# A change to a kernel

A Trainium2 kernel in Tile for eight cores. Each change is traced through the code before it is run; then its result is given, and at the end why.

## The inputs

From the reference program:

~~~python
D_MODEL = 2048
BATCH = 1
SEQ = 256
DEPTH = 1
SB_HEADS = 8
SB_HEAD_DIM = 128
SB_WIDTH = SB_HEADS * SB_HEAD_DIM
Q_BLOCK = 128
S5_WIDTH = 1024
S5_GROUP = 16
S5_GROUPS = S5_WIDTH // S5_GROUP
S5_STATE = 64
ML_HEADS = 4
ML_HEAD_DIM = 256
ML_WIDTH = ML_HEADS * ML_HEAD_DIM
ML_CHUNK = 64
ML_CONV = 4
N_GROUPS = 4
EXPERTS_PER_GROUP = 8
N_EXPERTS = N_GROUPS * EXPERTS_PER_GROUP
TOP_K = 2
EXPERT_FF = 256
EPS = 1e-6
IN_SIZES = (SB_WIDTH, SB_WIDTH, SB_WIDTH,
            S5_WIDTH,
            ML_WIDTH, ML_WIDTH, ML_WIDTH, ML_WIDTH,
            ML_HEADS, ML_HEADS,
            D_MODEL, D_MODEL, D_MODEL)
IN_COLS = sum(IN_SIZES)
kernel_name = "hybrid_sb_s5_mlstm_hmoe_adaln"
~~~

The reference program's inputs, by name, type and shape, before any split over the cores:

~~~text
x: bfloat16 [1, 256, 2048]
c: bfloat16 [1, 2048]
norm_mix_g: bfloat16 [1, 2048]
norm_moe_g: bfloat16 [1, 2048]
final_g: bfloat16 [2048]
w_ada: bfloat16 [1, 2048, 12288]
b_ada: bfloat16 [1, 12288]
w_in: bfloat16 [1, 2048, 14344]
ml_conv: bfloat16 [1, 4, 2048]
ml_i_bias: bfloat16 [1, 4]
ml_f_bias: bfloat16 [1, 4]
s5_lam_re: bfloat16 [1, 64, 64]
s5_lam_im: bfloat16 [1, 64, 64]
s5_log_dt: bfloat16 [1, 64]
s5_b_re: bfloat16 [1, 64, 64, 16]
s5_b_im: bfloat16 [1, 64, 64, 16]
s5_c_re: bfloat16 [1, 64, 16, 64]
s5_c_im: bfloat16 [1, 64, 16, 64]
s5_d: bfloat16 [1, 1024]
s5_w_glu: bfloat16 [1, 1024, 1024]
p_sb: bfloat16 [1, 1024, 2048]
p_s5: bfloat16 [1, 1024, 2048]
p_ml: bfloat16 [1, 1024, 2048]
w_out: bfloat16 [1, 2048, 2048]
moe_w_group: bfloat16 [1, 2048, 4]
moe_b_group: bfloat16 [1, 4]
moe_w_router: bfloat16 [1, 2048, 32]
moe_b_router: bfloat16 [1, 32]
moe_w1: bfloat16 [1, 32, 2048, 256]
moe_w3: bfloat16 [1, 32, 2048, 256]
moe_w2: bfloat16 [1, 32, 256, 2048]
~~~

## The kernel

This version passes the check below. Parts that the changes do not touch are left out, as marked.

~~~python
import numpy as np
import ml_dtypes
from concourse import mybir
import concourse.bass as bass
from concourse.replica_groups import get_cc_xor_peer_info
BF = mybir.dt.bfloat16
F32 = mybir.dt.float32
F16 = mybir.dt.float16
ACT = mybir.ActivationFunctionType
OP = mybir.AluOpType
AX = mybir.AxisListType
MAGIC = 12582912.0
TWO_PI = 6.283185307179586
D = 2048
EPS = 1e-6
CAP = 32
DBG = None
C8 = ("core_a", "core_b", "hbm")
GROUPS = [list(range(8))]
O_Q, O_K, O_V, O_U = 0, 1024, 2048, 3072
O_MQ, O_MK, O_MV, O_MO = 4096, 5120, 6144, 7168
O_IF, O_G = 8192, 8200
def input_shard_spec():
    return {
        "s5_lam_re": (None, C8, None),
# ... lines 26 to 45 left out
def kernel(tc, ins, outs):
    nc = tc.nc
    out = outs[0]
    V, S, P, T = nc.vector, nc.scalar, nc.gpsimd, nc.tensor
    SYNC = mybir.DependencyInfo(mybir.DependencyClass.Sync, mybir.DependencyReason.DATA)
    pid = nc.partition_id()
# ... lines 52 to 59 left out
    p_ = np.arange(128)
    i_ = np.arange(256)
    cb = np.zeros((128, 1192), np.float32)
    cb[:, 0:128] = np.eye(128)
    cb[:, 128:384] = i_[None, :] >= p_[:, None]
    cb[:, 384:512] = i_[None, :128] >= p_[:, None]
    cb[:, 512:640] = i_[None, :128] > p_[:, None]
    cb[:, 640:768] = i_[None, :128] <= p_[:, None]
    cb[:, 768:1024] = np.where(i_[None, :] > p_[:, None], 0.0, -1e30)
    cb[:, 1024:1152] = np.where(i_[None, :128] > p_[:, None], 0.0, -1e30)
    cb[:, 1152:1160] = (p_[:, None] // 16) == np.arange(8)[None, :]
    for i in range(4):
        cb[:, 1160 + i * 8:1168 + i * 8] = (2 * i + p_[:, None] // 64) == np.arange(8)[None, :]
# ... lines 73 to 75 left out
    INFLIGHT = 1100000
    def wload(dst, src, eng=None):
# ... lines 78 to 82 left out
        for old, bytes_ in reversed(bulk):
            out_ += bytes_
            if out_ > INFLIGHT:
                tc.add_manual_dep(d.ins, old.ins.name, SYNC, reason="throttle")
                break
        for g in gates:
            tc.add_manual_dep(d.ins, g.ins.name, SYNC, reason="gate")
        gates.clear()
        bulk.append((d, size))
        return d
    def wsplit(t, src, n, parts=4):
        for h_ in range(parts):
            a, b = h_ * n // parts, (h_ + 1) * n // parts
            wload(t[:, a:b], src[:, a:b])
    import contextlib
    es = contextlib.ExitStack()
    with es:
        es.enter_context(tc.manual_schedule())
        cpool = es.enter_context(tc.sbuf_pool(name="const", bufs=1))
# ... lines 102 to 105 left out
        def ps(shape=(128, 512), dt=F32, name="ps"):
            return psum.tile(list(shape), dt, name=name, tag="ps")
        def wunit(name):
            return wpool.tile([128, 16, 256], BF, name=name, tag="w8")
        ones_bf = cpool.tile([128, 256], BF, name="ones_bf")
        P.memset(ones_bf[:], 1.0)
        blob = cpool.tile([128, 1192], BF, name="blob")
        id_bf, cmask, ustr, negm = blob[:, 0:128], blob[:, 128:512], blob[:, 512:640], blob[:, 768:1152]
        mC, mB = blob[:, 1152:1160], blob[:, 1160:1192].rearrange("p (a b) -> p a b", a=4)
        neg_half = cpool.tile([128, 4], F32, name="neg_half")
        P.memset(neg_half[:], -0.5)
        vB = cpool.tile([64, 128], BF, name="vB")
        P.memset(vB[:], 0.0)
        ones_f = cpool.tile([128, 256], F32, name="ones_f")
        P.memset(ones_f[:], 1.0)
        id_f = cpool.tile([128, 128], F32, name="id_f")
        P.affine_select(out=id_f[:], in_=ones_f[:, 0:128], pattern=[[-1, 128]], compare_op=OP.is_equal, fill=0.0, base=0, channel_multiplier=1)
        iot = epool.tile([128, 256], F32, name="iot")
        P.iota(iot[:], pattern=[[1, 256]], base=0, channel_multiplier=0, allow_small_or_imprecise_dtypes=True)
        xq = epool.tile([128, 2, 260], F16, name="xq")
        P.memset(xq[:, :, 0:4], 0.0)
        cst = cpool.tile([16, 128], BF, name="cst")
# ... lines 128 to 130 left out
        vA = cpool.tile([24, 128], BF, name="vA")
        nc.scalar.dma_start(out=vA[0:16, :], in_=ins["norm_mix_g"][0, :].rearrange("(k q) -> k q", q=128))
        nc.scalar.dma_start(out=vA[16:24, :], in_=bada[0:4, bass.ds(pid * 2, 2), :])
        xs_ = epool.tile([128, 2, D], BF, name="x", tag="A8")
        for tt in range(2):
# ... lines 136 to 144 left out
        ldt = cpool.tile([4, 2], BF, name="ldt")
        nc.gpsimd.dma_start(out=ldt[:], in_=ins["s5_log_dt"][0, :].rearrange("(i g) -> i g", g=2))
        nc.gpsimd.dma_start(out=vB[32:40, :], in_=ins["ml_conv"][0].rearrange("j (b q) -> j b q", q=128)[:, bass.ds(par * 8 + head * 2, 2), :])
        bnat = [cpool.tile([128, 4, 16], BF, name="bre"), cpool.tile([128, 4, 16], BF, name="bim")]
        cnat = [cpool.tile([128, 64], BF, name="cre"), cpool.tile([128, 64], BF, name="cim")]
# ... lines 150 to 153 left out
        ss1 = cpool.tile([128, 2], F32, name="ss1")
        xnT = cpool.tile([128, 16, 256], F16, name="xnT", tag="X8")
        S.activation(xnT[:, 0:8, :].rearrange("p a b -> p (a b)"), xs_[:, 0, :], ACT.Square, accum_out=ss1[:, 0:1])
        V.scalar_tensor_tensor(xnT[:, 8:16, :].rearrange("p a b -> p (a b)"), xs_[:, 1, :], 1.0, xs_[:, 1, :], OP.mult, OP.mult, accum_out=ss1[:, 1:2])
        id_h = cpool.tile([128, 128], F16, name="id_h")
# ... lines 159 to 161 left out
        cact = cpool.tile([128, 16], F16, name="cact")
        S.activation(cact[:], cps[:, 0:16], ACT.Silu)
        T.transpose(cps[:, 64:88], vA[:], id_bf[0:24, 0:24])
        vecA = cpool.tile([128, 24], F32, name="vecA")
        V.tensor_copy(vecA[:], cps[:, 64:88])
        e1o = cpool.tile([128, 8, 4], F32, name="e1o")
        e2o = cpool.tile([128, 8, 256], F16, name="e2o", tag="E2O")
        y_2 = cpool.tile([128, 2, 8, 256], F16, name="y_2", tag="YA")
        y_sb, y_s5 = y_2[:, 0], y_2[:, 1]
        y_ml = cpool.tile([128, 8, 256], F16, name="y_ml")
        e4t = cpool.tile([128, 2, 8, 256], F16, name="e4o")
        e4o = [e4t[:, 0], e4t[:, 1]]
        e4s = cpool.tile([128, 8, 2], F32, name="e4s")
        xA = cpool.tile([128, 2, 256], F16, name="xA")
        xB = cpool.tile([128, 2, 256], F16, name="xB")
        xC = cpool.tile([128, 2, 512], F16, name="xC")
        xD = cpool.tile([128, 2, 256], F16, name="xD")
        cc1 = es.enter_context(contextlib.ExitStack())
        cc = cc1.enter_context(tc.collective(replica_groups=GROUPS, shared_outs=[e1o[:], e2o[:], y_2[:], y_ml[:], xA[:], xB[:], xC[:], xD[:], e4t[:], e4s[:]], sems=12))
        sm = list(cc.sems)
        def gather(dst, src, sem, pat="R p f -> S p R f"):
            inc = cc.remote_dma_broadcast_einops(dst, src, remote_sem=sem, repeat=pat)
            cc.wait_inc(sem, inc, acquire=[dst])
        def pair_send(dst, src, sem):
            incs = set()
            for arm in tc.SwitchCoreId([mybir.EngineType.Pool], n=128):
                to = get_cc_xor_peer_info(arm.logical, 1, node_id_4=arm.node_id_4)
                cc.remote_dma(dst[:, arm.logical % 2, :], src, remote_sem=sem, pid=to.peer_pid, routing_id=to.peer_routing_id, dma_engine_mask=to.peer_dma_mask)
                incs.add(bin(to.peer_dma_mask).count("1"))
            (inc,) = incs
            cc.wait_inc(sem, inc, acquire=[dst[:]])
        rs1 = cpool.tile([128, 2], F32, name="rs1")
        xn16 = cpool.tile([128, 2, D], F16, name="xn16", tag="T8")
        V.tensor_scalar(rs1[:], ss1[:], 1.0 / D, EPS, OP.mult, OP.add)
        P.tensor_tensor(rs1[:], rs1[:], neg_half[:, 0:2], OP.pow)
        ifb = cpool.tile([8, 1], BF, name="ifb")
        nc.gpsimd.dma_start(out=ifb[0:4, :], in_=ins["ml_i_bias"][0, :].rearrange("(a b) -> a b", b=1))
        nc.gpsimd.dma_start(out=ifb[4:8, :], in_=ins["ml_f_bias"][0, :].rearrange("(a b) -> a b", b=1))
        sel = cpool.tile([8, 2, 128], F32, name="sel")
        nc.gpsimd.dma_start(out=sel[:].rearrange("a b c -> a (b c)"), in_=sel_dram[bass.ds(head * 8, 8), :])
        for tt in range(2):
            V.tensor_scalar(xn16[:, tt, :], xs_[:, tt, :], rs1[:, tt:tt + 1], None, OP.mult)
        eps1 = ps(name="eps1")
        def matvec(s):
            for j in range(2):
                for k in range(16):
                    T.matmul(eps1[:, s * 2 + j:s * 2 + j + 1], lhsT=a1[s][:, k, j * 128:(j + 1) * 128], rhs=cact[:, k:k + 1], start=(k == 0), stop=(k == 15))
        matvec(0)
        def xtr(kq):
            xp = ps((128, 1024), F16, "xp")
            for k4 in range(4):
                k = kq * 4 + k4
                for tt in range(2):
                    T.transpose(xp[:, k4 * 256 + tt * 128:k4 * 256 + tt * 128 + 128], xn16[:, tt, k * 128:(k + 1) * 128], id_h[:])
            if kq % 2 == 0:
                V.tensor_copy(xnT[:, kq * 4:kq * 4 + 4, :].rearrange("p a b -> p (a b)"), xp[:])
            else:
                S.copy(xnT[:, kq * 4:kq * 4 + 4, :].rearrange("p a b -> p (a b)"), xp[:])
# ... lines 220 to 222 left out
        vecB = cpool.tile([128, 64], F32, name="vecB")
        V.tensor_copy(vecB[:], vps[:, 0:64])
        dtr = cpool.tile([4, 2, 64], F32, name="dtr")
# ... lines 226 to 228 left out
        dts = cpool.tile([128, 4], F32, name="dts")
        S.activation(dts[:], dps[:, 0:4], ACT.Exp)
        sv = cpool.tile([128, 24, 4], F32, name="sv")
        def c4(i):
            return sv[:, i, :]
        lre, lim = vecB[:, 1:5], vecB[:, 5:9]
        A_, PH, N_, HF, TA, T1, EM1, RR, SH, SB_, EB, NRE, NIM, DEN, RDEN, CR, CI, TMP, TMP2, CB = range(20)
# ... lines 236 to 240 left out
        S.activation(c4(TA), c4(A_), ACT.Tanh, scale=0.5)
        S.activation(c4(SH), c4(PH), ACT.Sin, scale=TWO_PI / 2)
        S.activation(c4(SB_), c4(PH), ACT.Sin, scale=TWO_PI)
        xtr(1)
        matvec(1)
        e1i = cpool.tile([128, 4], F32, name="e1i")
# ... lines 247 to 250 left out
        V.tensor_scalar(c4(T1), c4(TA), -1.0, 1.0, OP.mult, OP.add)
        V.reciprocal(c4(T1), c4(T1))
        V.scalar_tensor_tensor(c4(EM1), c4(TA), 2.0, c4(T1), OP.mult, OP.mult)
        V.tensor_scalar(c4(RR), c4(EM1), 1.0, None, OP.add)
        V.tensor_tensor(c4(TMP), c4(SH), c4(SH), OP.mult)
        V.scalar_tensor_tensor(c4(TMP), c4(TMP), -2.0, c4(RR), OP.mult, OP.mult)
        V.tensor_tensor(c4(NRE), c4(TMP), c4(EM1), OP.add)
        V.tensor_tensor(c4(NIM), c4(RR), c4(SB_), OP.mult)
        V.tensor_tensor(c4(DEN), lre, lre, OP.mult)
        V.tensor_tensor(c4(TMP), lim, lim, OP.mult)
        V.tensor_tensor(c4(DEN), c4(DEN), c4(TMP), OP.add)
        V.reciprocal(c4(RDEN), c4(DEN))
        V.tensor_tensor(c4(TMP), c4(NRE), lre, OP.mult)
        V.tensor_tensor(c4(TMP2), c4(NIM), lim, OP.mult)
        V.tensor_tensor(c4(TMP), c4(TMP), c4(TMP2), OP.add)
        V.tensor_tensor(c4(CR), c4(TMP), c4(RDEN), OP.mult)
        V.tensor_tensor(c4(TMP), c4(NIM), lre, OP.mult)
        V.tensor_tensor(c4(TMP2), c4(NRE), lim, OP.mult)
        V.tensor_tensor(c4(TMP), c4(TMP), c4(TMP2), OP.subtract)
        V.tensor_tensor(c4(CI), c4(TMP), c4(RDEN), OP.mult)
        ltri = cpool.tile([128, 128], F32, name="ltri")
        S.copy(ltri[:], blob[:, 640:768])
        dgc = epool.tile([128, 8, 128], BF, name="dgc", tag="A4")
# ... lines 274 to 276 left out
        win = ins["w_in"][0].rearrange("(k p) c -> p k c", p=128)
        def wl256(t, off, idx):
            wsplit(t, win[:, :, bass.ds(idx * 256 + off, 256)], 16)
        w_a, w_b, w_c, w_d = wunit("w_a"), wunit("w_b"), wunit("w_c"), wunit("w_d")
        w_g = [wunit(f"w_g{b}") for b in range(3)]
        wif = cpool.tile([128, 16, 8], BF, name="wif")
# ... lines 283 to 289 left out
        wglu = epool.tile([128, 8, 128], BF, name="wglu")
# ... lines 291 to 293 left out
        wpa = cpool.tile([128, 2, 8, 256], BF, name="wpa", tag="WA")
        wpm = cpool.tile([128, 8, 256], BF, name="wpm", tag="WM")
# ... lines 296 to 298 left out
        a2 = {}
        def wlada(q):
            a2[q] = wunit(f"ada{q}")
            wsplit(a2[q], wada[q][:, :, bass.ds(pid * 256, 256)], 16)
# ... lines 303 to 308 left out
        bg = cpool.tile([128, 3, 256], F32, name="bg")
        bgb = cpool.tile([128, 3, 256], BF, name="bgb")
        badaw = ins["b_ada"][0, :].rearrange("(s c) -> s c", s=6)
        for i, s in enumerate((2, 4, 5)):
            nc.gpsimd.dma_start(out=bgb[:, i, :], in_=badaw[s, bass.ds(pid * 256, 256)].partition_broadcast(128))
        gng = cpool.tile([128, 256], BF, name="gng")
        nc.gpsimd.dma_start(out=gng[:], in_=ins["norm_moe_g"][0, :].partition_broadcast(128))
        gfin = cpool.tile([128, 256], BF, name="gfin")
        nc.gpsimd.dma_start(out=gfin[:], in_=ins["final_g"][:].partition_broadcast(128))
        brt = cpool.tile([128, 36], BF, name="brt")
        nc.gpsimd.dma_start(out=brt[:, 0:4], in_=ins["moe_b_group"][0, :].partition_broadcast(128))
        nc.gpsimd.dma_start(out=brt[:, 4:36], in_=ins["moe_b_router"][0, :].partition_broadcast(128))
        wrb = cpool.tile([128, 2, 36], BF, name="wrb")
        nc.gpsimd.dma_start(out=wrb[:, :, 0:4], in_=ins["moe_w_group"][0].rearrange("(j p) e -> p j e", p=128))
        nc.gpsimd.dma_start(out=wrb[:, :, 4:36], in_=ins["moe_w_router"][0].rearrange("(j p) e -> p j e", p=128))
        xsl = cpool.tile([128, 2, 256], BF, name="xsl")
        nc.gpsimd.dma_start(out=xsl[:], in_=ins["x"][0].rearrange("(t p) c -> p t c", p=128)[:, :, bass.ds(pid * 256, 256)])
        Asc = cpool.tile([128, 16], F32, name="Asc")
        Ash = cpool.tile([128, 16], F32, name="Ash")
        V.scalar_tensor_tensor(Asc[:].rearrange("p (r j) -> p r j", j=2), e1o[:, :, 2:4], 1.0, vecA[:, 0:16].rearrange("p (r j) -> p r j", j=2), OP.add, OP.mult)
        V.tensor_copy(Ash[:].rearrange("p (r j) -> p r j", j=2), e1o[:, :, 0:2])
        hT = epool.tile([128, 16, 256], F16, name="hT", tag="A8")
        for k in range(16):
            if k % 3 == 2:
                S.activation(hT[:, k, :], xnT[:, k, :], ACT.Identity, bias=Ash[:, k:k + 1], scale=Asc[:, k:k + 1])
            else:
                V.tensor_scalar(hT[:, k, :], xnT[:, k, :], Asc[:, k:k + 1], Ash[:, k:k + 1], OP.mult, OP.add)
        def projT(dst, w):
            for k in range(16):
                T.matmul(dst, lhsT=w(k), rhs=hT[:, k, :], start=(k == 0), stop=(k == 15))
        def proj2(w, dst, snd, sem):
            pp2 = ps(name="pp2")
            for r in range(2):
                projT(pp2[:, r * 256:(r + 1) * 256], lambda k: w[:, k, r * 128:(r + 1) * 128])
            pv = pp2[:].rearrange("p (c t) -> p c t", c=2)
            S.copy(snd[:], pv[:, bass.ds(opp, 1), :])
            S.copy(dst[:, bass.ds(par, 1), :], pv[:, bass.ds(par, 1), :])
            pair_send(dst, snd[:, 0, :], sem)
        sA = epool.tile([128, 1, 256], F16, name="sA")
        sB = epool.tile([128, 1, 256], F16, name="sB")
        sC = epool.tile([128, 512], F16, name="sC")
        sD = epool.tile([128, 2, 128], F16, name="sD")
        proj2(w_a, xA, sA, sm[5])
        uT = xA[:, 0, :]
        angrnd = cpool.tile([128, 2, 4, 256], F32, name="angrnd", tag="T8")
        ang, rnd = angrnd[:, 0], angrnd[:, 1]
        cosT = epool.tile([128, 4, 256], F16, name="cosT")
        sinT = epool.tile([128, 4, 256], F16, name="sinT")
# ... lines 357 to 360 left out
        S.activation(ang, rnd, ACT.Sin, scale=TWO_PI / 2)
        S.activation(ang, ang, ACT.Square, scale=2.0 ** 0.5)
        proj2(w_b, xB, sB, sm[6])
        bb = cpool.tile([128, 2, 4, 16], F32, name="bb")
        btmp = cpool.tile([128, 4, 16], F32, name="btmp")
        def bc(i):
            return c4(i).unsqueeze(2).to_broadcast([128, 4, 16])
        V.tensor_tensor(bb[:, 0], bnat[0][:], bc(CR), OP.mult)
# ... lines 369 to 373 left out
        bexp = epool.tile([128, 2, 4, 8, 16], BF, name="bexp", tag="D2")
        for ri in range(2):
            V.tensor_tensor(bexp[:, ri], bb[:, ri].unsqueeze(2).to_broadcast([128, 4, 8, 16]), mB.unsqueeze(3).to_broadcast([128, 4, 8, 16]), OP.mult)
        cexp = epool.tile([128, 2, 8, 64], BF, name="cexp", tag="E2")
        for ri in range(2):
            V.tensor_tensor(cexp[:, ri], cnat[ri][:].unsqueeze(1).to_broadcast([128, 8, 64]), mC.unsqueeze(2).to_broadcast([128, 8, 64]), OP.mult)
        Bm = epool.tile([128, 2, 4, 128], BF, name="Bm")
# ... lines 381 to 386 left out
        Cm = epool.tile([128, 3, 4, 128], BF, name="Cm")
# ... lines 388 to 396 left out
        bu = [epool.tile([128, 4, 256], F16, name="bur"), epool.tile([128, 4, 256], F16, name="bui")]
# ... lines 398 to 404 left out
        dgD = cpool.tile([128, 128], BF, name="dgD")
# ... lines 406 to 413 left out
        ifs = cpool.tile([8, 256], F32, name="ifs")
        ifb_f = cpool.tile([8, 1], F32, name="ifb_f")
        V.tensor_copy(ifb_f[:], ifb[:])
        V.tensor_scalar(ifs[:], ifp[0:8, 0:256], ifb_f[:], None, OP.add)
        t03 = cpool.tile([128, 4, 4, 256], F16, name="s5t", tag="T8")
# ... lines 419 to 421 left out
        V.tensor_tensor(t1, bu[1][:], sinT[:], OP.mult)
# ... lines 423 to 425 left out
        zr = epool.tile([128, 4, 256], F16, name="zr", tag="D2")
        zi = epool.tile([128, 4, 256], F16, name="zi", tag="E2")
        def scan(dst, src, i):
            V.tensor_tensor_scan(dst[:, i, :], c4(RR)[:, i:i + 1].to_broadcast([128, 256]), src[:, i, :], 0.0, OP.mult, OP.add)
        scan(zr, t0, 0)
        scan(zr, t0, 1)
        zps = ps(name="zps")
        T.matmul(zps[:, 0:256], lhsT=xB[:, 1, 0:128], rhs=xB[:, 0, :], start=True, stop=True)
        T.matmul(zps[:, 256:384], lhsT=xB[:, 1, 128:256], rhs=xB[:, 0, 128:256], start=True, stop=True)
        zm = epool.tile([128, 384], F32, name="zm")
        V.scalar_tensor_tensor(zm[:], zps[:, 0:384], 128.0 ** -0.5, negm, OP.mult, OP.add)
        sp = epool.tile([128, 384], F32, name="sp")
# ... lines 438 to 446 left out
        cth = epool.tile([128, 512], F16, name="cth")
        S.activation(cth[:], cp[:], ACT.Tanh, scale=0.5)
        lf = epool.tile([128, 256], F32, name="lf")
        le = epool.tile([128, 256], F32, name="le")
        fpre = epool.tile([128, 256], F32, name="fpre")
# ... lines 452 to 467 left out
        for tt in range(2):
# ... lines 469 to 481 left out
        gth = cpool.tile([128, 3, 512], F16, name="gth")
        gp_ = {}
        def gate(b, r):
            if r == 0:
                gp_[b] = ps(name="gp")
            projT(gp_[b][:, r * 256:(r + 1) * 256], lambda k: w_g[b][:, k, r * 128:(r + 1) * 128])
            if r == 1:
                S.activation(gth[:, b, :], gp_[b][:], ACT.Tanh, scale=0.5)
# ... lines 490 to 499 left out
        yg = cpool.tile([128, 256], F16, name="yg")
        S.activation(yg[:], yps[:, 0:256], ACT.Gelu_apprx_tanh)
        gather(e2o[:], yg[:], sm[1])
        th = epool.tile([128, 256], F32, name="th")
        S.activation(th[:], xA[:, 1, :], ACT.Tanh, scale=0.5)
        V.tensor_tensor(zm[:], zm[:], rps[:, 0:384], OP.subtract)
        wsb = epool.tile([128, 384], F16, name="wsb")
        S.activation(wsb[:], zm[:], ACT.Exp)
        gate(0, 1)
        Bc = epool.tile([128, 256], F32, name="Bc")
        V.tensor_tensor_scan(Bc[:], ones_f[:], lf[:], 0.0, OP.mult, OP.add)
        aa = epool.tile([128, 256], F32, name="aa")
        V.tensor_tensor(aa[:], ib[:, 0:256], Bc[:], OP.subtract)
        Mx = epool.tile([128, 256], F32, name="Mx")
        V.tensor_tensor_scan(Mx[:], aa[:], aa[:], 0.0, OP.max, OP.max)
        en = epool.tile([128, 256], F32, name="en")
        V.tensor_tensor(en[:], Bc[:], Mx[:], OP.add)
        S.activation(en[:], en[:], ACT.Exp, scale=-1.0)
        ap_ = cpool.tile([128, 2], F32, name="ap_")
        jnk = epool.tile([128, 128], F32, name="jnk")
        for b in range(2):
            V.scalar_tensor_tensor(jnk[:], aa[:, b * 128:(b + 1) * 128], 1.0, id_f[:], OP.mult, OP.mult, accum_out=ap_[:, b:b + 1])
        dT = epool.tile([128, 384], F32, name="dT")
        V.tensor_scalar(dT[:, 0:256], Mx[:], ap_[:, 0:1], 0.0, OP.subtract, OP.max)
        V.tensor_scalar(dT[:, 256:384], Mx[:, 128:256], ap_[:, 1:2], 0.0, OP.subtract, OP.max)
        dTb = epool.tile([128, 384], F16, name="dTb")
        S.activation(dTb[:], dT[:], ACT.Exp, scale=-1.0)
        V.tensor_tensor(dTb[:], dTb[:], cmask, OP.mult)
# ... lines 528 to 532 left out
        wml = epool.tile([128, 384], F16, name="wml")
# ... lines 534 to 538 left out
        yso = cpool.tile([128, 256], F16, name="yso")
# ... lines 540 to 542 left out
        ndp = ps(name="ndp")
# ... lines 544 to 550 left out
        th2 = epool.tile([128, 256], F32, name="th2")
        S.activation(th2[:], gps[:, 0:256], ACT.Tanh, scale=0.5)
        V.tensor_scalar(th2[:], th2[:], 0.5, 0.5, OP.mult, OP.add)
        y5o = cpool.tile([128, 256], F16, name="y5o")
# ... lines 555 to 562 left out
        V.reciprocal(en[:], en[:])
        V.tensor_tensor(en[:], en[:], th[:], OP.mult)
        ymo = cpool.tile([128, 256], F16, name="ymo")
        V.tensor_tensor(ymo[:], ndp[:, 0:256], en[:], OP.mult)
        gather(y_ml[:], ymo[:], sm[2])
        def adavec(i, w):
            ap2 = ps(name="ap2")
            for k in range(16):
                T.matmul(ap2[:, 0:256], lhsT=cbc[:, k, :], rhs=w[:, k, :], start=(k == 0), stop=(k == 15))
            V.tensor_tensor(bg[:, i, :], ap2[:, 0:256], bgb[:, i, :], OP.add)
# ... lines 573 to 576 left out
        sh2l = cpool.tile([128, 2], F32, name="sh2l")
        V.tensor_tensor(sh2l[:], sh2p[:, 0:2], vecA[:, 22:24], OP.add)
        es_early.close()
        lpool = es.enter_context(tc.sbuf_pool(name="late", bufs=1, reuse_waits="tile"))
        iosl = lpool.tile([128, CAP], F32, name="iosl")
        P.iota(iosl[:], pattern=[[1, CAP]], base=0, channel_multiplier=0, allow_small_or_imprecise_dtypes=True)
        cbc = lpool.tile([128, 16, 128], F16, name="cbc", tag="Q4")
        S.copy(cbc[:], cact[:].unsqueeze(2).to_broadcast([128, 16, 128]))
        w1t, w3t, w2t = [], [], []
        for e in range(4):
            for nm, lst in (("moe_w1", w1t), ("moe_w3", w3t)):
                t_ = wunit(f"{nm}{e}") if e < 3 else cpool.tile([128, 16, 256], BF, name=f"{nm}{e}", tag="WA" if nm == "moe_w1" else "YA")
                wsplit(t_, ins[nm][0, e].rearrange("(k p) f -> p k f", p=128), 16)
                lst.append(t_)
        macc = lpool.tile([128, 512], F32, name="macc", tag="N2")
        mtmp = lpool.tile([128, 512], F32, name="mtmp", tag="O2")
        e4i = [lpool.tile([128, 256], F16, name="e4i0"), lpool.tile([128, 256], F16, name="e4i1")]
        gather(e4s[:], sh2l[:], sm[9])
        wrf = lpool.tile([128, 2, 36], F32, name="wrf")
        V.tensor_copy(wrf[:], wrb[:])
        shl = lpool.tile([128, 2, 128], F32, name="shl")
        V.tensor_copy(shl[:], sh2l[:].unsqueeze(2).to_broadcast([128, 2, 128]))
        adavec(0, a2[2])
        adavec(1, a2[4])
# ... lines 601 to 609 left out
        e5f = lpool.tile([128, 110], F32, name="e5f")
# ... lines 611 to 623 left out
        V.tensor_scalar(bg[:, 0, :], bg[:, 0, :], 0.5, None, OP.mult)
        V.scalar_tensor_tensor(bg[:, 1, :], bg[:, 1, :], 1.0, gng[:], OP.add, OP.mult)
        cc1.close()
        e5b = cpool.tile([128, 8, 512], F16, name="e5b", tag="T8")
        e5a = cpool.tile([128, 8, 110], F32, name="e5a", tag="E2O")
        cc2 = contextlib.ExitStack()
        cc = cc2.enter_context(tc.collective(replica_groups=GROUPS, shared_outs=[e5a[:], e5b[:]], sems=2))
        sm = list(cc.sems)
        def gather(dst, src, sem, pat="R p f -> S p R f"):
            inc = cc.remote_dma_broadcast_einops(dst, src, remote_sem=sem, repeat=pat)
            cc.wait_inc(sem, inc, acquire=[dst])
        adavec(2, a2[5])
        x2 = lpool.tile([128, 2, 256], F32, name="x2")
        xsf = lpool.tile([128, 2, 256], F32, name="xsf", tag="N2")
        e5ib = lpool.tile([128, 512], F16, name="e5ib")
        sq = lpool.tile([128, 256], F32, name="sq")
        for tt in range(2):
# ... lines 641 to 650 left out
        sh2 = lpool.tile([128, 16], F32, name="sh2")
        V.tensor_copy(sh2[:].rearrange("p (r j) -> p r j", j=2), e4s[:])
        xsT = lpool.tile([128, 2, 256], F32, name="xsT", tag="O2")
        for tt in range(2):
# ... lines 655 to 659 left out
        for tt in range(2):
# ... lines 661 to 665 left out
        for e in range(4):
            t_ = wpool.tile([128, 2, D], BF, name=f"moew2{e}", tag="w8") if e < 3 else cpool.tile([128, 2, D], BF, name="moew23", tag="X8")
# ... lines 668 to 671 left out
        rt = lpool.tile([128, 110], F32, name="rt")
        V.tensor_reduce(rt[:], e5a[:].rearrange("p r f -> p f r"), AX.X, OP.add)
        rr = lpool.tile([128, 2], F32, name="rr")
# ... lines 675 to 677 left out
        bias = lpool.tile([128, 36], F32, name="bias")
        V.tensor_tensor(bias[:], rt[:, 74:110], brt[:], OP.add)
        lg = lpool.tile([128, 2, 36], F32, name="lg")
        for tt in range(2):
            V.scalar_tensor_tensor(lg[:, tt, :], rtv[:, tt, 0:36], rr[:, tt:tt + 1], bias[:], OP.mult, OP.add)
        el = lpool.tile([128, 2, 8], F32, name="el")
        V.tensor_copy(el[:], lg[:, :, bass.ds(head * 8 + 4, 8)])
        gl = lpool.tile([128, 2, 1], F32, name="gl")
        V.tensor_copy(gl[:], lg[:, :, bass.ds(head, 1)])
        gm = lpool.tile([128, 2, 1], F32, name="gm")
        V.tensor_reduce(gm[:], lg[:, :, 0:4], AX.X, OP.max)
        isg = lpool.tile([128, 2, 1], F32, name="isg")
        V.tensor_tensor(isg[:], gl[:], gm[:], OP.is_equal)
        m1 = lpool.tile([128, 2, 1], F32, name="m1")
        V.tensor_reduce(m1[:], el[:], AX.X, OP.max)
        eq = lpool.tile([128, 2, 8], F32, name="eq")
        V.tensor_tensor(eq[:], el[:], m1[:].to_broadcast([128, 2, 8]), OP.is_equal)
        e2_ = lpool.tile([128, 2, 8], F32, name="e2_")
        V.scalar_tensor_tensor(e2_[:], eq[:], -1e30, el[:], OP.mult, OP.add)
        m2 = lpool.tile([128, 2, 1], F32, name="m2")
        V.tensor_reduce(m2[:], e2_[:], AX.X, OP.max)
        msk = lpool.tile([128, 2, 8], F32, name="msk")
# ... lines 700 to 702 left out
        s4 = lpool.tile([128, 2, 4], F32, name="s4")
        s4b = lpool.tile([128, 2, 4], BF, name="s4b")
        V.tensor_copy(s4b[:], msk[:, :, bass.ds(sub, 4)])
        V.tensor_copy(s4[:], msk[:, :, bass.ds(sub, 4)])
        al = lpool.tile([128, 3, 2, 4, 8], F32, name="al")
        am = lpool.tile([128, 3, 2, 4], F32, name="am")
        mskb = lpool.tile([128, 2, 32], BF, name="mskb")
        cmax = lpool.tile([1, 1], F32, name="cmax")
        cnt = lpool.tile([1, 1], mybir.dt.int32, name="cnt")
        def bc8(i):
            return am[:, i].unsqueeze(3).to_broadcast([128, 2, 4, 8])
        def count_tokens():
            ev = lg[:, :, 4:36].rearrange("p t (g e) -> p t g e", g=4)
            V.tensor_reduce(am[:, 0], ev, AX.X, OP.max)
# ... lines 717 to 727 left out
        ge = lpool.tile([128, 2, 4], F32, name="ge")
        gs = lpool.tile([128, 2, 1], F32, name="gs")
        ex = lpool.tile([128, 2, 8], F32, name="ex")
        d2 = lpool.tile([128, 2, 1], F32, name="d2")
        g4 = lpool.tile([128, 2, 4], F32, name="g4")
        def gate_weights():
            V.tensor_tensor(ge[:], lg[:, :, 0:4], gm[:].to_broadcast([128, 2, 4]), OP.subtract)
            V.tensor_tensor(ex[:], el[:], m1[:].to_broadcast([128, 2, 8]), OP.subtract)
# ... lines 736 to 746 left out
        e6o = [lpool.tile([128, 8, 256], F16, name="e6o0", tag="Q4"), cpool.tile([128, 8, 256], F16, name="e6o1", tag="WM")]
        e7o = [lpool.tile([128, 8, 129], F32, name="e7o0"), lpool.tile([128, 8, 129], F32, name="e7o1")]
        e7i = [lpool.tile([128, 129], F32, name="e7i0"), lpool.tile([128, 129], F32, name="e7i1")]
        cc3 = contextlib.ExitStack()
        cc = cc3.enter_context(tc.collective(replica_groups=GROUPS, shared_outs=[e6o[0][:], e6o[1][:], e7o[0][:], e7o[1][:]], sems=4))
        sm = list(cc.sems)
        def gather(dst, src, sem, pat="R p f -> S p R f"):
            inc = cc.remote_dma_broadcast_einops(dst, src, remote_sem=sem, repeat=pat)
            cc.wait_inc(sem, inc, acquire=[dst])
        pp = ps(name="pp")
        T.matmul(pp[:, 0:4], lhsT=ustr, rhs=s4b[:, 0, :], start=True, stop=True)
        T.matmul(pp[:, 4:8], lhsT=ustr, rhs=s4b[:, 1, :], start=True, stop=False)
        T.matmul(pp[:, 4:8], lhsT=ones_bf[:, 0:128], rhs=s4b[:, 0, :], start=False, stop=True)
        pos = lpool.tile([128, 8], F32, name="pos")
        V.tensor_copy(pos[:], pp[:, 0:8])
        rsel = lpool.tile([128, 2, 4], F32, name="rsel")
# ... lines 763 to 765 left out
        Sg = lpool.tile([128, 8, CAP], F16, name="Sg")
        Sc = lpool.tile([128, 8, CAP], F16, name="Sc")
        seq = lpool.tile([128, 8, CAP], F32, name="seq")
        hg = lpool.tile([128, 16, 128], F16, name="hg")
        Gm = lpool.tile([128, 256], F16, name="Gm")
        hid = lpool.tile([128, 4, 2, CAP], F16, name="hid")
        sil = lpool.tile([128, 4, 2, CAP], F16, name="sil")
        ye = lpool.tile([128, D], F16, name="ye")
        e6i = [lpool.tile([128, 8, 256], F16, name="e6i0", tag="M4"), lpool.tile([128, 8, 256], F16, name="e6i1", tag="P4")]
        def moe_pass(first):
            V.tensor_tensor(seq[:], iosl[:].unsqueeze(1).to_broadcast([128, 8, CAP]), pos[:].unsqueeze(2).to_broadcast([128, 8, CAP]), OP.is_equal)
            V.tensor_tensor(Sg[:], seq[:], rself, OP.mult)
# ... lines 778 to 828 left out
        x3 = lpool.tile([128, 2, 256], F32, name="x3")
        s7 = lpool.tile([128, 2], F32, name="s7")
        fo = cpool.tile([128, 2, 8, 256], BF, name="fo", tag="e4o")
        def finish(cc, sm):
            for tt in range(2):
                inc = cc.remote_dma_broadcast_einops(e6o[tt][:], e6i[tt][:], remote_sem=sm[tt], rearrange="R p S f -> S p R f")
                cc.wait_inc(sm[tt], inc, acquire=[e6o[tt][:]])
            for tt in range(2):
                e7f = e7i[tt][:, 128:129]
                fs = ps(name="fs")
                for r in range(8):
                    T.matmul(fs[:, 0:256], lhsT=id_h[:], rhs=e6o[tt][:, r, :], start=(r == 0), stop=(r == 7))
                V.tensor_tensor(x3[:, tt, :], fs[:, 0:256], bg[:, 2, :], OP.mult)
                V.tensor_tensor(x3[:, tt, :], x3[:, tt, :], x2[:, tt, :], OP.add)
                S.activation(sq[:], x3[:, tt, :], ACT.Square, accum_out=e7f)
                V.tensor_tensor(e7i[tt][:, 0:128].bitcast(F16), x3[:, tt, :], gfin[:], OP.mult)
                inc = cc.remote_dma_broadcast_einops(e7o[tt][:], e7i[tt][:], remote_sem=sm[2 + tt], repeat="R p f -> S p R f")
                cc.wait_inc(sm[2 + tt], inc, acquire=[e7o[tt][:]])
            for tt in range(2):
                V.tensor_reduce(s7[:, tt:tt + 1], e7o[tt][:, :, 128], AX.X, OP.add)
                V.tensor_scalar(s7[:, tt:tt + 1], s7[:, tt:tt + 1], 1.0 / D, EPS, OP.mult, OP.add)
                P.tensor_tensor(s7[:, tt:tt + 1], s7[:, tt:tt + 1], neg_half[:, 0:1], OP.pow)
                V.tensor_scalar(fo[:, tt], e7o[tt][:, :, 0:128].bitcast(F16), s7[:, tt:tt + 1], None, OP.mult)
                nc.sync.dma_start(out=out[0, tt * 128:(tt + 1) * 128, :], in_=fo[:, tt].rearrange("p a b -> p (a b)"))
        FSO = [e6o[0][:], e6o[1][:], e7o[0][:], e7o[1][:]]
# ... lines 854 to 863 left out
~~~

## The check

Each version is built for the chip and then run in the instruction-level simulator with its race detector on. The run must end, and the outputs must be finite and agree with the reference within bounds. A version can fail by a data race, a semaphore race, a deadlock, NaN or inf, wrong values, a read of memory that it has not written, or a refusal by the build. The simulator fills memory that was never written with NaN and refuses most reads of bytes that still belong to an earlier tile. Tile gives a tile its slot at its first write; tiles of one tag take their slots in the order in which the code first writes them, while other ready work may be reordered; a deadlock over slots is found when the kernel is built.

## Change 1, to the kernel above

~~~diff
--- before.py
+++ after.py
@@ -58,18 +58,11 @@
         sel_np[h, 4 + h, 1, :] = 1.0
     sel_dram = nc.inline_tensor(sel_np.reshape(32, 256), name="selhead")
     p_ = np.arange(128)
-    i_ = np.arange(256)
-    cb = np.zeros((128, 1192), np.float32)
+    cb = np.zeros((128, 168), np.float32)
     cb[:, 0:128] = np.eye(128)
-    cb[:, 128:384] = i_[None, :] >= p_[:, None]
-    cb[:, 384:512] = i_[None, :128] >= p_[:, None]
-    cb[:, 512:640] = i_[None, :128] > p_[:, None]
-    cb[:, 640:768] = i_[None, :128] <= p_[:, None]
-    cb[:, 768:1024] = np.where(i_[None, :] > p_[:, None], 0.0, -1e30)
-    cb[:, 1024:1152] = np.where(i_[None, :128] > p_[:, None], 0.0, -1e30)
-    cb[:, 1152:1160] = (p_[:, None] // 16) == np.arange(8)[None, :]
+    cb[:, 128:136] = (p_[:, None] // 16) == np.arange(8)[None, :]
     for i in range(4):
-        cb[:, 1160 + i * 8:1168 + i * 8] = (2 * i + p_[:, None] // 64) == np.arange(8)[None, :]
+        cb[:, 136 + i * 8:144 + i * 8] = (2 * i + p_[:, None] // 64) == np.arange(8)[None, :]
     cb_dram = nc.inline_tensor(cb.astype(ml_dtypes.bfloat16), name="cblob")
     bulk = []
     gates = []
@@ -109,9 +102,15 @@
             return wpool.tile([128, 16, 256], BF, name=name, tag="w8")
         ones_bf = cpool.tile([128, 256], BF, name="ones_bf")
         P.memset(ones_bf[:], 1.0)
-        blob = cpool.tile([128, 1192], BF, name="blob")
-        id_bf, cmask, ustr, negm = blob[:, 0:128], blob[:, 128:512], blob[:, 512:640], blob[:, 768:1152]
-        mC, mB = blob[:, 1152:1160], blob[:, 1160:1192].rearrange("p (a b) -> p a b", a=4)
+        blob = cpool.tile([128, 168], BF, name="blob")
+        id_bf, mC, mB = blob[:, 0:128], blob[:, 128:136], blob[:, 136:168].rearrange("p (a b) -> p a b", a=4)
+        cmask = cpool.tile([128, 384], BF, name="cmask")
+        ustr = cpool.tile([128, 128], BF, name="ustr")
+        negm = cpool.tile([128, 384], BF, name="negm")
+        P.memset(negm[:], 0.0)
+        ltri = cpool.tile([128, 128], F32, name="ltri")
+        def tri(dst, src, sign, base, fill, n):
+            P.affine_select(out=dst, in_=src, pattern=[[sign, n]], compare_op=OP.is_ge, fill=fill, base=base, channel_multiplier=-sign)
         neg_half = cpool.tile([128, 4], F32, name="neg_half")
         P.memset(neg_half[:], -0.5)
         vB = cpool.tile([64, 128], BF, name="vB")
@@ -248,28 +247,6 @@
         gather(e1o[:], e1i[:], sm[0])
         for kq in (2, 3):
             xtr(kq)
-        V.tensor_scalar(c4(T1), c4(TA), -1.0, 1.0, OP.mult, OP.add)
-        V.reciprocal(c4(T1), c4(T1))
-        V.scalar_tensor_tensor(c4(EM1), c4(TA), 2.0, c4(T1), OP.mult, OP.mult)
-        V.tensor_scalar(c4(RR), c4(EM1), 1.0, None, OP.add)
-        V.tensor_tensor(c4(TMP), c4(SH), c4(SH), OP.mult)
-        V.scalar_tensor_tensor(c4(TMP), c4(TMP), -2.0, c4(RR), OP.mult, OP.mult)
-        V.tensor_tensor(c4(NRE), c4(TMP), c4(EM1), OP.add)
-        V.tensor_tensor(c4(NIM), c4(RR), c4(SB_), OP.mult)
-        V.tensor_tensor(c4(DEN), lre, lre, OP.mult)
-        V.tensor_tensor(c4(TMP), lim, lim, OP.mult)
-        V.tensor_tensor(c4(DEN), c4(DEN), c4(TMP), OP.add)
-        V.reciprocal(c4(RDEN), c4(DEN))
-        V.tensor_tensor(c4(TMP), c4(NRE), lre, OP.mult)
-        V.tensor_tensor(c4(TMP2), c4(NIM), lim, OP.mult)
-        V.tensor_tensor(c4(TMP), c4(TMP), c4(TMP2), OP.add)
-        V.tensor_tensor(c4(CR), c4(TMP), c4(RDEN), OP.mult)
-        V.tensor_tensor(c4(TMP), c4(NIM), lre, OP.mult)
-        V.tensor_tensor(c4(TMP2), c4(NRE), lim, OP.mult)
-        V.tensor_tensor(c4(TMP), c4(TMP), c4(TMP2), OP.subtract)
-        V.tensor_tensor(c4(CI), c4(TMP), c4(RDEN), OP.mult)
-        ltri = cpool.tile([128, 128], F32, name="ltri")
-        S.copy(ltri[:], blob[:, 640:768])
         dgc = epool.tile([128, 8, 128], BF, name="dgc", tag="A4")
         for j in range(4):
             for r in range(2):
@@ -307,14 +284,13 @@
         wo = wunit("wo")
         wsplit(wo, ins["w_out"][0].rearrange("(k p) c -> p k c", p=128), 16)
         bg = cpool.tile([128, 3, 256], F32, name="bg")
-        bgb = cpool.tile([128, 3, 256], BF, name="bgb")
-        badaw = ins["b_ada"][0, :].rearrange("(s c) -> s c", s=6)
+        rows = cpool.tile([1, 5, 256], BF, name="rows")
+        badaw = ins["b_ada"][0, :].rearrange("(o s c) -> o s c", o=1, s=6)
         for i, s in enumerate((2, 4, 5)):
-            nc.gpsimd.dma_start(out=bgb[:, i, :], in_=badaw[s, bass.ds(pid * 256, 256)].partition_broadcast(128))
-        gng = cpool.tile([128, 256], BF, name="gng")
-        nc.gpsimd.dma_start(out=gng[:], in_=ins["norm_moe_g"][0, :].partition_broadcast(128))
-        gfin = cpool.tile([128, 256], BF, name="gfin")
-        nc.gpsimd.dma_start(out=gfin[:], in_=ins["final_g"][:].partition_broadcast(128))
+            nc.gpsimd.dma_start(out=rows[:, i, :], in_=badaw[:, s, bass.ds(pid * 256, 256)])
+        nc.gpsimd.dma_start(out=rows[:, 3, :], in_=ins["norm_moe_g"][0:1, :])
+        nc.gpsimd.dma_start(out=rows[:, 4, :], in_=ins["final_g"][:].rearrange("(o c) -> o c", o=1))
+        gng = cpool.tile([128, 2, 256], BF, name="gng")
         brt = cpool.tile([128, 36], BF, name="brt")
         nc.gpsimd.dma_start(out=brt[:, 0:4], in_=ins["moe_b_group"][0, :].partition_broadcast(128))
         nc.gpsimd.dma_start(out=brt[:, 4:36], in_=ins["moe_b_router"][0, :].partition_broadcast(128))
@@ -361,6 +337,26 @@
         S.activation(ang, rnd, ACT.Sin, scale=TWO_PI / 2)
         S.activation(ang, ang, ACT.Square, scale=2.0 ** 0.5)
         proj2(w_b, xB, sB, sm[6])
+        V.tensor_scalar(c4(T1), c4(TA), -1.0, 1.0, OP.mult, OP.add)
+        V.reciprocal(c4(T1), c4(T1))
+        V.scalar_tensor_tensor(c4(EM1), c4(TA), 2.0, c4(T1), OP.mult, OP.mult)
+        V.tensor_scalar(c4(RR), c4(EM1), 1.0, None, OP.add)
+        V.tensor_tensor(c4(TMP), c4(SH), c4(SH), OP.mult)
+        V.scalar_tensor_tensor(c4(TMP), c4(TMP), -2.0, c4(RR), OP.mult, OP.mult)
+        V.tensor_tensor(c4(NRE), c4(TMP), c4(EM1), OP.add)
+        V.tensor_tensor(c4(NIM), c4(RR), c4(SB_), OP.mult)
+        V.tensor_tensor(c4(DEN), lre, lre, OP.mult)
+        V.tensor_tensor(c4(TMP), lim, lim, OP.mult)
+        V.tensor_tensor(c4(DEN), c4(DEN), c4(TMP), OP.add)
+        V.reciprocal(c4(RDEN), c4(DEN))
+        V.tensor_tensor(c4(TMP), c4(NRE), lre, OP.mult)
+        V.tensor_tensor(c4(TMP2), c4(NIM), lim, OP.mult)
+        V.tensor_tensor(c4(TMP), c4(TMP), c4(TMP2), OP.add)
+        V.tensor_tensor(c4(CR), c4(TMP), c4(RDEN), OP.mult)
+        V.tensor_tensor(c4(TMP), c4(NIM), lre, OP.mult)
+        V.tensor_tensor(c4(TMP2), c4(NRE), lim, OP.mult)
+        V.tensor_tensor(c4(TMP), c4(TMP), c4(TMP2), OP.subtract)
+        V.tensor_tensor(c4(CI), c4(TMP), c4(RDEN), OP.mult)
         bb = cpool.tile([128, 2, 4, 16], F32, name="bb")
         btmp = cpool.tile([128, 4, 16], F32, name="btmp")
         def bc(i):
@@ -419,6 +415,12 @@
         t0, t1, t2, t3 = t03[:, 0], t03[:, 1], t03[:, 2], t03[:, 3]
         V.tensor_tensor(t0, bu[0][:], cosT[:], OP.mult)
         P.tensor_tensor(t3, bu[0][:], sinT[:], OP.mult)
+        tri(negm[:, 0:256], negm[:, 0:256], 1, -1, -1e30, 256)
+        tri(negm[:, 256:384], negm[:, 256:384], 1, -1, -1e30, 128)
+        tri(ltri[:], ones_f[:, 0:128], -1, 0, 0.0, 128)
+        tri(cmask[:, 0:256], ones_bf[:], 1, 0, 0.0, 256)
+        tri(cmask[:, 256:384], ones_bf[:, 0:128], 1, 0, 0.0, 128)
+        tri(ustr[:], ones_bf[:, 0:128], 1, -1, 0.0, 128)
         V.tensor_tensor(t1, bu[1][:], sinT[:], OP.mult)
         V.tensor_tensor(t0, t0, t1, OP.add)
         V.tensor_tensor(t2, bu[1][:], cosT[:], OP.mult)
@@ -429,11 +431,13 @@
             V.tensor_tensor_scan(dst[:, i, :], c4(RR)[:, i:i + 1].to_broadcast([128, 256]), src[:, i, :], 0.0, OP.mult, OP.add)
         scan(zr, t0, 0)
         scan(zr, t0, 1)
+        cbc = cpool.tile([128, 16, 128], F16, name="cbc", tag="Q4")
+        P.tensor_copy(cbc[:], cact[:].unsqueeze(2).to_broadcast([128, 16, 128]))
         zps = ps(name="zps")
         T.matmul(zps[:, 0:256], lhsT=xB[:, 1, 0:128], rhs=xB[:, 0, :], start=True, stop=True)
         T.matmul(zps[:, 256:384], lhsT=xB[:, 1, 128:256], rhs=xB[:, 0, 128:256], start=True, stop=True)
         zm = epool.tile([128, 384], F32, name="zm")
-        V.scalar_tensor_tensor(zm[:], zps[:, 0:384], 128.0 ** -0.5, negm, OP.mult, OP.add)
+        V.scalar_tensor_tensor(zm[:], zps[:, 0:384], 128.0 ** -0.5, negm[:], OP.mult, OP.add)
         sp = epool.tile([128, 384], F32, name="sp")
         V.scalar_tensor_tensor(sp[:], zm[:], -1.0, zm[:], OP.mult, OP.min)
         S.activation(sp[:], sp[:], ACT.Exp)
@@ -524,7 +528,7 @@
         V.tensor_scalar(dT[:, 256:384], Mx[:, 128:256], ap_[:, 1:2], 0.0, OP.subtract, OP.max)
         dTb = epool.tile([128, 384], F16, name="dTb")
         S.activation(dTb[:], dT[:], ACT.Exp, scale=-1.0)
-        V.tensor_tensor(dTb[:], dTb[:], cmask, OP.mult)
+        V.tensor_tensor(dTb[:], dTb[:], cmask[:], OP.mult)
         scp = ps(name="scp")
         for r in range(2):
             T.matmul(scp[:, 0:256], lhsT=qkT[:, 2 + r, 0:128], rhs=qkT[:, r, :], start=(r == 0), stop=(r == 1))
@@ -560,16 +564,21 @@
         V.tensor_scalar(en[:], en[:], 1.0 / 64.0, None, OP.mult)
         V.scalar_tensor_tensor(en[:], ndp[:, 256:512], -1.0, en[:], OP.mult, OP.max)
         V.tensor_tensor(en[:], ndp[:, 256:512], en[:], OP.max)
-        V.reciprocal(en[:], en[:])
-        V.tensor_tensor(en[:], en[:], th[:], OP.mult)
+        V.tensor_tensor(th[:], ndp[:, 0:256], th[:], OP.mult)
         ymo = cpool.tile([128, 256], F16, name="ymo")
-        V.tensor_tensor(ymo[:], ndp[:, 0:256], en[:], OP.mult)
+        P.tensor_tensor(ymo[:], th[:], en[:], OP.divide)
         gather(y_ml[:], ymo[:], sm[2])
         def adavec(i, w):
             ap2 = ps(name="ap2")
             for k in range(16):
-                T.matmul(ap2[:, 0:256], lhsT=cbc[:, k, :], rhs=w[:, k, :], start=(k == 0), stop=(k == 15))
-            V.tensor_tensor(bg[:, i, :], ap2[:, 0:256], bgb[:, i, :], OP.add)
+                T.matmul(ap2[:, 0:256], lhsT=cbc[:, k, :], rhs=w[:, k, :], start=(k == 0), stop=False)
+            T.matmul(ap2[:, 0:256], lhsT=ones_bf[0:1, 0:128], rhs=rows[:, i, :], start=False, stop=True)
+            if i == 0:
+                V.tensor_scalar(bg[:, i, :], ap2[:, 0:256], 0.5, None, OP.mult)
+            elif i == 1:
+                V.scalar_tensor_tensor(bg[:, i, :], ap2[:, 0:256], 1.0, gng[:, 0, :], OP.add, OP.mult)
+            else:
+                S.copy(bg[:, i, :], ap2[:, 0:256])
         sh2p = ps(name="sh2p")
         for j in range(2):
             for k in range(16):
@@ -580,8 +589,6 @@
         lpool = es.enter_context(tc.sbuf_pool(name="late", bufs=1, reuse_waits="tile"))
         iosl = lpool.tile([128, CAP], F32, name="iosl")
         P.iota(iosl[:], pattern=[[1, CAP]], base=0, channel_multiplier=0, allow_small_or_imprecise_dtypes=True)
-        cbc = lpool.tile([128, 16, 128], F16, name="cbc", tag="Q4")
-        S.copy(cbc[:], cact[:].unsqueeze(2).to_broadcast([128, 16, 128]))
         w1t, w3t, w2t = [], [], []
         for e in range(4):
             for nm, lst in (("moe_w1", w1t), ("moe_w3", w3t)):
@@ -596,8 +603,10 @@
         V.tensor_copy(wrf[:], wrb[:])
         shl = lpool.tile([128, 2, 128], F32, name="shl")
         V.tensor_copy(shl[:], sh2l[:].unsqueeze(2).to_broadcast([128, 2, 128]))
+        gnp = ps(name="gnp")
+        T.matmul(gnp[:], lhsT=ones_bf[0:1, 0:128], rhs=rows[:, 3:5, :].rearrange("p a b -> p (a b)"), start=True, stop=True)
+        S.copy(gng[:].rearrange("p a b -> p (a b)"), gnp[:])
         adavec(0, a2[2])
-        adavec(1, a2[4])
         for n_, (b, yb) in enumerate(((0, y_sb), (1, y_s5))):
             mp = ps(name="mgp")
             for j in range(2):
@@ -621,8 +630,6 @@
             V.scalar_tensor_tensor(half, gth[:, 2, :].rearrange("p (j t) -> p j t", j=2)[:, :, th_ * 128:(th_ + 1) * 128], 1.0, mp[:, 0:256].rearrange("p (j t) -> p j t", j=2), OP.add, OP.mult)
             V.tensor_tensor(e4i[th_][:].rearrange("p (j t) -> p j t", j=2), half, macc[:].rearrange("p (j t) -> p j t", j=2)[:, :, th_ * 128:(th_ + 1) * 128], OP.add)
             gather(e4o[th_], e4i[th_][:], sm[10 + th_])
-        V.tensor_scalar(bg[:, 0, :], bg[:, 0, :], 0.5, None, OP.mult)
-        V.scalar_tensor_tensor(bg[:, 1, :], bg[:, 1, :], 1.0, gng[:], OP.add, OP.mult)
         cc1.close()
         e5b = cpool.tile([128, 8, 512], F16, name="e5b", tag="T8")
         e5a = cpool.tile([128, 8, 110], F32, name="e5a", tag="E2O")
@@ -632,7 +639,7 @@
         def gather(dst, src, sem, pat="R p f -> S p R f"):
             inc = cc.remote_dma_broadcast_einops(dst, src, remote_sem=sem, repeat=pat)
             cc.wait_inc(sem, inc, acquire=[dst])
-        adavec(2, a2[5])
+        adavec(1, a2[4])
         x2 = lpool.tile([128, 2, 256], F32, name="x2")
         xsf = lpool.tile([128, 2, 256], F32, name="xsf", tag="N2")
         e5ib = lpool.tile([128, 512], F16, name="e5ib")
@@ -663,6 +670,7 @@
             V.tensor_copy(e5f[:, tt * 37:tt * 37 + 36], rp[:, tt * 64:tt * 64 + 36])
         gather(e5a[:], e5f[:], sm[0])
         gather(e5b[:], e5ib[:], sm[1])
+        adavec(2, a2[5])
         for e in range(4):
             t_ = wpool.tile([128, 2, D], BF, name=f"moew2{e}", tag="w8") if e < 3 else cpool.tile([128, 2, D], BF, name="moew23", tag="X8")
             for hh in range(2):
@@ -744,7 +752,7 @@
             V.tensor_tensor(ex[:], ex[:], d2[:].to_broadcast([128, 2, 8]), OP.mult)
             V.tensor_copy(g4[:], ex[:, :, bass.ds(sub, 4)])
         cc2.close()
-        e6o = [lpool.tile([128, 8, 256], F16, name="e6o0", tag="Q4"), cpool.tile([128, 8, 256], F16, name="e6o1", tag="WM")]
+        e6o = [cpool.tile([128, 8, 256], F16, name="e6o0", tag="Q4"), cpool.tile([128, 8, 256], F16, name="e6o1", tag="WM")]
         e7o = [lpool.tile([128, 8, 129], F32, name="e7o0"), lpool.tile([128, 8, 129], F32, name="e7o1")]
         e7i = [lpool.tile([128, 129], F32, name="e7i0"), lpool.tile([128, 129], F32, name="e7i1")]
         cc3 = contextlib.ExitStack()
@@ -754,8 +762,8 @@
             inc = cc.remote_dma_broadcast_einops(dst, src, remote_sem=sem, repeat=pat)
             cc.wait_inc(sem, inc, acquire=[dst])
         pp = ps(name="pp")
-        T.matmul(pp[:, 0:4], lhsT=ustr, rhs=s4b[:, 0, :], start=True, stop=True)
-        T.matmul(pp[:, 4:8], lhsT=ustr, rhs=s4b[:, 1, :], start=True, stop=False)
+        T.matmul(pp[:, 0:4], lhsT=ustr[:], rhs=s4b[:, 0, :], start=True, stop=True)
+        T.matmul(pp[:, 4:8], lhsT=ustr[:], rhs=s4b[:, 1, :], start=True, stop=False)
         T.matmul(pp[:, 4:8], lhsT=ones_bf[:, 0:128], rhs=s4b[:, 0, :], start=False, stop=True)
         pos = lpool.tile([128, 8], F32, name="pos")
         V.tensor_copy(pos[:], pp[:, 0:8])
@@ -841,15 +849,17 @@
                 V.tensor_tensor(x3[:, tt, :], fs[:, 0:256], bg[:, 2, :], OP.mult)
                 V.tensor_tensor(x3[:, tt, :], x3[:, tt, :], x2[:, tt, :], OP.add)
                 S.activation(sq[:], x3[:, tt, :], ACT.Square, accum_out=e7f)
-                V.tensor_tensor(e7i[tt][:, 0:128].bitcast(F16), x3[:, tt, :], gfin[:], OP.mult)
+                V.tensor_tensor(e7i[tt][:, 0:128].bitcast(F16), x3[:, tt, :], gng[:, 1, :], OP.mult)
                 inc = cc.remote_dma_broadcast_einops(e7o[tt][:], e7i[tt][:], remote_sem=sm[2 + tt], repeat="R p f -> S p R f")
                 cc.wait_inc(sm[2 + tt], inc, acquire=[e7o[tt][:]])
             for tt in range(2):
                 V.tensor_reduce(s7[:, tt:tt + 1], e7o[tt][:, :, 128], AX.X, OP.add)
                 V.tensor_scalar(s7[:, tt:tt + 1], s7[:, tt:tt + 1], 1.0 / D, EPS, OP.mult, OP.add)
                 P.tensor_tensor(s7[:, tt:tt + 1], s7[:, tt:tt + 1], neg_half[:, 0:1], OP.pow)
-                V.tensor_scalar(fo[:, tt], e7o[tt][:, :, 0:128].bitcast(F16), s7[:, tt:tt + 1], None, OP.mult)
-                nc.sync.dma_start(out=out[0, tt * 128:(tt + 1) * 128, :], in_=fo[:, tt].rearrange("p a b -> p (a b)"))
+                V.tensor_scalar(fo[:, tt, 0:5], e7o[tt][:, 0:5, 0:128].bitcast(F16), s7[:, tt:tt + 1], None, OP.mult)
+                nc.sync.dma_start(out=out[0, tt * 128:(tt + 1) * 128, 0:1280], in_=fo[:, tt, 0:5].rearrange("p a b -> p (a b)"))
+                S.activation(fo[:, tt, 5:8], e7o[tt][:, 5:8, 0:128].bitcast(F16), ACT.Copy, scale=s7[:, tt:tt + 1])
+                nc.scalar.dma_start(out=out[0, tt * 128:(tt + 1) * 128, 1280:2048], in_=fo[:, tt, 5:8].rearrange("p a b -> p (a b)"))
         FSO = [e6o[0][:], e6o[1][:], e7o[0][:], e7o[1][:]]
         finish(cc, sm)
         cc3.close()
~~~

### Trace

1. Hunks in diff order.
 - Constant table: `cb` shrinks from 1192 to 168 columns.
 - `blob` becomes [128, 168]. `cmask`, `ustr`, `negm` become tiles, `ltri` is declared early, and `tri` is defined.
 - The twenty vector lines for `T1` to `CI`, and the `ltri` copy, leave their old place.
 - `bgb` and `gfin` go. `rows` [1, 5, 256] and a wider `gng` [128, 2, 256] come.
 - The twenty lines return after `proj2(w_b, ...)`.
 - Six `tri` calls are added after the `t3` product.
 - `cbc` moves to `cpool`, tag Q4, and is written by Pool.
 - The `negm[:]` and `cmask[:]` spellings.
 - `ymo` becomes a Pool divide.
 - `adavec` gains a bias matmul and folds in the scalings. The late `cbc` and the two scaling lines go.
 - `gnp` is added. `adavec(1)` moves into the second collective, and `adavec(2)` follows the e5 gathers.
 - `e6o[0]` moves to `cpool`, tag Q4. `ustr[:]` spellings.
 - `finish` reads `gng[:, 1, :]` and splits the last scaling and the store.

2. Table indices. The identity stays at 0:128. `mC` moves from 1152:1160 to 128:136. The loop `cb[:, 136 + i * 8:144 + i * 8]` gives 136:144 for i=0, 152:160 for i=2 and 160:168 for i=3. `mB` reads 136:168 as four groups of eight. The load of `blob` is left out; the printed declarations of table and tile agree at 168.

3. Mask values. `tri(dst, src, sign, base, fill, n)` evaluates `base + sign*i - sign*p >= 0`, keeping the source where true.
 - `negm`: sign 1, base -1 gives i - p - 1 >= 0, so i > p keeps 0.0 and the rest gets -1e30. At p=0, i=0 is filled and i=1 kept, as the old `np.where` had it. The second part repeats this for 128 columns.
 - `ltri`: sign -1, base 0 gives p - i >= 0, so i <= p keeps 1.0, as old columns 640:768.
 - `cmask`: i >= p for 256 and then 128 columns. `ustr`: i > p.
 All four match, and the BF rounding of -1e30 is unchanged.

4. Are the masks written before they are read? `P.memset(negm[:], 0.0)` precedes the two in-place selects, which cover 0:256 and 256:384. `ltri` and `cmask` are written whole from `ones_f` and `ones_bf`. Apart from the in-place selects, the first printed read of `negm` is the `zm` line, after the first two scans; `cmask` is read at `dTb`, `ustr` at `pp`. Some lines between old and new places are left out; the printed ones name no mask earlier. In-place selection keeps each partition on its own Pool core, so the skill's caution about one core reading another's partitions does not bite. The operands are all SBUF, which Pool can reach.

5. Moved `T1` to `CI` chain. Does anything read `RR`, `CR` or `CI` before the new place? Printed readers are `bc(CR)` at `bb` and `c4(RR)` in `scan`, both later. The sine steps printed between use `ang` and `rnd`. Inputs `TA`, `SH`, `SB_` sit in their own `sv` columns, and `lre`, `lim` in `vecB`, with no printed overwrite between. No wait disappears, since Tile derives semaphores from the accesses.

6. `rows`. `badaw` is [1, 6, 2048]; `badaw[:, s, ds]` is [1, 256] and fits `rows[:, i, :]`. The old code broadcast `norm_moe_g` row 0 and `final_g` into 256 columns, so both are 256 wide here. Slots 0, 1, 2 take s = 2, 4, 5; slots 3 and 4 take the gains. All five are written before the first matmul on them.

7. `adavec`. Sixteen matmuls run k=0 with `start=True`, k=15 with `stop=False`, then a K=1 matmul of `ones_bf[0:1, 0:128]` with `rows[:, i, :]` closes the group in the same 256 columns of one bank. Both operands start at partition 0. The product puts the row on all 128 partitions, so it equals `+ bgb`. For i=0 the result is halved, for i=1 it is (x+1)*gain, for i=2 copied: the old arithmetic. Vector and scalar engines may read PSUM, and each line has one PSUM input.

8. `gnp`. One matmul of 512 FP32 columns fills exactly one bank. `S.copy` writes all of `gng`, and this comes before `adavec(1)`, which reads `gng[:, 0, :]`. The halves are norm gain, as read in `adavec(1)`, and final gain, as read in `finish`. BF values times one return exactly.

9. Do the moved calls leave `bg` late? `bg[:, 1, :]` is written before the `x2` loop, in which lines are left out. `bg[:, 2, :]` has its printed reader in `finish`, after `adavec(2)`. `bg[:, 0, :]` keeps its early place.

10. Weight slots under tag w8. `moe_w1` and `moe_w3` tiles are first written before `adavec(0)`; could a load wait for `a2[4]` while `adavec(1)` waits for that load? `adavec(1)` needs `a2[4]`, `cbc`, `rows` and `gng`, all first written earlier. `adavec(1)` precedes the expert matmuls; the printed merge ahead of it reads mixture outputs. `moew2` loads follow `adavec(2)` in code, so they may wait for `a2[5]` without a loop. The throttle edges point back to older loads, as printed. The pool's slot count is left out; nothing in `adavec` consumes the w1/w3 loads.

11. Tag Q4. `cbc` is 16*128*2 = 4096 bytes; `e6o0` is 8*256*2 = 4096. The last printed reader of `cbc` is `adavec(2)`, ahead of the third collective that lists `e6o[0][:]`. `cact` is written by Silu long before Pool copies it. Neither can be needed by the other in a circle.

12. Space. `blob` falls 2048 bytes and the three masks add 1792. `bgb` and `gfin` free 2048, `gng` adds 512 and `rows` takes 2560. Together that is +768 bytes; step 1 shows `cbc` adding 4096 more to `cpool`, while `lpool` loses the Q4 slot. So the long-lived pool grows 4864 bytes per partition during the early phase. Pool totals depend on left-out declarations, so this stays a risk of refusal.

13. `ymo`. Old: `ndp * (th / en)`. New: `th = ndp * th` on vector with one PSUM input, then Pool divides SBUF `th` by SBUF `en`. `en` is no longer inverted and has no printed later reader. Pool never touches PSUM. The Trainium skill does not say whether Pool takes divide; the passing code uses `OP.pow` there, which shows only that its ALU goes beyond add and multiply.

14. `finish` split. Blocks 0:5 cover columns 0:1280, blocks 5:8 cover 1280:2048; bitcast of 128 FP32 gives 256 F16, so shapes are [128, 5, 256] and [128, 3, 256]. The ScalarE scale is `s7`, one value per partition, which the skill allows as a pointer operand. The two engines write disjoint bytes of `fo`, and each DMA reads only its own part. `e7o` is read only after `wait_inc` with `acquire`. Any second call of `finish` is left out.

15. Weighing. No printed line yields a fault. The riskiest new access is the reuse of tag Q4 by a remote-written `e6o[0]`, closed by `adavec(2, a2[5])` standing ahead of `cc3`. What remains are the 4864 bytes and the divide on Pool, both refusals if anything. The forecast is a pass.

Verdict before the run: it passes the check (chance of passing: 75 in 100).

### Result

The version was refused by the build.

~~~text
AssertionError: tensor_tensor on nc.gpsimd: divide with in0 dt.float32, in1 dt.float32 and out dt.float16 has no Pool-engine datapath: with a floating-point out the Pool engine runs only pow, or add, subtract and mult on floating-point inputs (neuron-cc: NCC_IBIR766 "the Pool engine only supports pow/add/subtract/mult for float TensorTensor", or NCC_IXCG966 / NCC_IXCG083 when in0 is a 32- or 64-bit integer); use nc.vector.tensor_tensor
~~~

## Trying a fix

The message says that the Pool engine has no datapath for a `divide` with `in0` float32, `in1` float32 and `out` float16; for a floating-point output it lists `pow`, or `add`, `subtract` and `mult` on floating-point inputs. Step 13 left this point open. The only printed division is `P.tensor_tensor(ymo[:], th[:], en[:], OP.divide)`, where `th` and `en` are F32 and `ymo` is F16. The change set it off by removing `V.reciprocal(en[:], en[:])` and giving the quotient to Pool. A repair has to supply the same quotient from allowed operations: the reciprocal of `en` on the vector engine, as before, then a Pool `mult`. That keeps the final product on Pool and the PSUM read in the `th` line. The other printed Pool `tensor_tensor` lines use `pow` and `mult`.

~~~diff
--- before.py
+++ after.py
@@ -567,5 +567,6 @@
         V.tensor_tensor(th[:], ndp[:, 0:256], th[:], OP.mult)
         ymo = cpool.tile([128, 256], F16, name="ymo")
-        P.tensor_tensor(ymo[:], th[:], en[:], OP.divide)
+        V.reciprocal(en[:], en[:])
+        P.tensor_tensor(ymo[:], th[:], en[:], OP.mult)
         gather(y_ml[:], ymo[:], sm[2])
         def adavec(i, w):
~~~

`mult` with F32 inputs and an F16 output is in the message's list, and `V.reciprocal` on `en` stood in the passing kernel. `th / en` becomes `th * (1 / en)`, a rounding difference only, and no tile is added. The refusal may have hidden a later one: the 4864 further bytes in the long-lived pool, the wait order after the moved `adavec` calls, or the Pool masks. A pass remains likely. Chance of passing: 80 in 100.

The patched version passed the check.

The run confirms the cause and that the kernel with the Pool `mult` builds and passes the check; the patched version was not run on a chip. The patch cures the fault: the refused operation is gone and the quotient stays the same up to rounding. It gives up a part of the change, since the vector engine again takes the reciprocal of `en`. The product stays on Pool. The risks of space and wait order did not show.

## Why change 1 failed

The rule that decides the case comes from the message: the build matches operation and dtypes of a Pool `tensor_tensor` against a short list, and with a floating-point output divide is not on it. The refusal falls when the instruction is built, whatever the schedule or the data. Before the change, these lines were protected because the reciprocal and both products after it ran on the vector engine.

On a chip. The build refuses this version, so no program exists and nothing reaches a chip.

The trace in hindsight. Step 13 reached the right line and left it open. It observed that `OP.pow` in the passing code "shows only that its ALU goes beyond add and multiply", and one admitted operation indeed says nothing of another. The printed Pool lines showed `tensor_tensor` with `OP.pow`, with `OP.mult` in the `t3` product, and now with `OP.divide`, so the divide was a new pair of engine and operation with nothing to support it. The replaced lines also showed the quotient taken through `V.reciprocal`. The false step is step 15: its "No printed line yields a fault" is refuted by the divide line, and it took the reuse of tag Q4 for the riskiest new access. It named the divide as a possible refusal, yet forecast a pass.

Step 12 counts right: 768 bytes and the 4096 of `cbc`, which move from `lpool` to `cpool`, make 4864 bytes of growth in the early phase. The patched version has the same tiles and passed, so space was no fault.

To carry over. When a change moves elementwise arithmetic to the Pool engine, check the operation together with its dtypes: for `tensor_tensor` with a floating-point output the message allows only pow, or add, subtract and mult on floating-point inputs. Another operation already running there is no evidence for a new one.
